# A change to a kernel

A Trainium2 kernel in Tile. Each change is traced through the code before it is run; then its result is given, and at the end why.

## The inputs

From the reference program:

~~~python
D_MODEL = 2048
BATCH = 1
SEQ = 256
DEPTH = 2
GRID_W = 64
CTX_LEN = 256
EPS = 1e-6
NA_HEADS = 16
NA_HEAD_DIM = 128
NA_WIDTH = NA_HEADS * NA_HEAD_DIM
NA_KH = 8
NA_KW = 16
SSD_HEAD_DIM = 64
SSD_WIDTH = D_MODEL
SSD_HEADS = SSD_WIDTH // SSD_HEAD_DIM
SSD_GROUPS = 8
SSD_HPG = SSD_HEADS // SSD_GROUPS
SSD_STATE = 128
SSD_CONV = 5
SSD_CHUNK = 128
SSD_XBC = SSD_WIDTH + 2 * SSD_GROUPS * SSD_STATE
SC_WIDTH = D_MODEL
SC_CONV = 3
MIX_WIDTH = NA_WIDTH + SSD_WIDTH
COL_Q = 0
COL_GATE_A = COL_Q + NA_WIDTH
COL_Z = COL_GATE_A + NA_WIDTH
COL_K = COL_Z + SSD_WIDTH
COL_V = COL_K + NA_WIDTH
COL_XBC = COL_V + NA_WIDTH
COL_DT = COL_XBC + SSD_XBC
EVEN_IN = COL_DT + 2 * SSD_HEADS
ODD_IN = 4 * SC_WIDTH
N_EVEN = (DEPTH + 1) // 2
N_ODD = DEPTH // 2
kernel_name = 'hybrid_natten_ssd_shortconv_dit'
_drawn_inputs = setup_inputs
def setup_inputs(seed: int = 0) -> dict:
    key = jax.random.key(seed)
    ks = jax.random.split(key, 21)
    nrm = jax.random.normal
    dt0 = jnp.exp(jax.random.uniform(ks[11], (N_EVEN, 2, SSD_HEADS), minval=float(np.log(1e-3)), maxval=float(np.log(1e-1))))
    return {
        'x': nrm(ks[0], (BATCH, SEQ, D_MODEL), jnp.float32),
        'c': nrm(ks[1], (BATCH, D_MODEL), jnp.float32),
        'ctx': nrm(ks[2], (BATCH, CTX_LEN, D_MODEL), jnp.float32),
        'c_ctx': nrm(ks[3], (D_MODEL,), jnp.float32),
        'ada_w': nrm(ks[4], (DEPTH, D_MODEL, 3 * D_MODEL), jnp.float32) * (0.5 * D_MODEL ** -0.5),
        'ada_b': nrm(ks[5], (DEPTH, 3 * D_MODEL), jnp.float32) * 0.02,
        'norm_g': 1.0 + 0.05 * nrm(ks[6], (DEPTH, D_MODEL), jnp.float32),
        'na_ssd_w_in': nrm(ks[7], (N_EVEN, D_MODEL, EVEN_IN), jnp.float32) * D_MODEL ** -0.5,
        'ssd_conv_w': nrm(ks[8], (N_EVEN, SSD_CONV, SSD_XBC), jnp.float32) * SSD_CONV ** -0.5,
        'ssd_conv_b': nrm(ks[9], (N_EVEN, SSD_XBC), jnp.float32) * 0.02,
        'ssd_a_log': jnp.log(jax.random.uniform(ks[10], (N_EVEN, 2, SSD_HEADS), minval=1.0, maxval=16.0)),
        'ssd_dt_bias': dt0 + jnp.log(-jnp.expm1(-dt0)),
        'ssd_d': 1.0 + 0.1 * nrm(ks[12], (N_EVEN, SSD_HEADS), jnp.float32),
        'ssd_norm_g': 1.0 + 0.05 * nrm(ks[13], (N_EVEN, SSD_WIDTH), jnp.float32),
        'q_norm_g': 1.0 + 0.05 * nrm(ks[14], (N_EVEN, NA_HEAD_DIM), jnp.float32),
        'k_norm_g': 1.0 + 0.05 * nrm(ks[15], (N_EVEN, NA_HEAD_DIM), jnp.float32),
        'na_rpb': nrm(ks[16], (N_EVEN, NA_HEADS, 2 * NA_KH - 1, 2 * NA_KW - 1), jnp.float32) * 0.1,
        'na_ssd_w_out': nrm(ks[17], (N_EVEN, MIX_WIDTH, D_MODEL), jnp.float32) * MIX_WIDTH ** -0.5,
        'sc_w_in': nrm(ks[18], (N_ODD, D_MODEL, ODD_IN), jnp.float32) * D_MODEL ** -0.5,
        'sc_conv_w': nrm(ks[19], (N_ODD, SC_CONV, SC_WIDTH), jnp.float32) * SC_CONV ** -0.5,
        'sc_w_out': nrm(ks[20], (N_ODD, SC_WIDTH, D_MODEL), jnp.float32) * SC_WIDTH ** -0.5,
    }
def setup_inputs(seed=0):
    import zlib
    import numpy as np
    out = dict(_drawn_inputs(seed))
    spreads = {}
    factors = {'ctx': 3.036,
     'ssd_conv_b': 8.0,
     'ssd_d': 7.602,
     'ssd_norm_g': 4.706,
     'q_norm_g': 8.0,
     'k_norm_g': 8.0,
     'na_rpb': 64.0}
    for name, (base, spread) in spreads.items():
        noise = np.random.default_rng([zlib.crc32(name.encode()), seed]).standard_normal(out[name].shape)
        drawn = base * np.exp(spread * noise) if base else spread * noise
        out[name] = jnp.asarray(drawn.astype(out[name].dtype))
    for name, factor in factors.items():
        out[name] = (out[name] * factor).astype(out[name].dtype)
    return out
~~~

## The kernel

This version passes the check below. Parts that the changes do not touch are left out, as marked.

~~~python
from collections import defaultdict, deque
from contextlib import ExitStack
import concourse.bass as bass
import concourse.tile as tile
from concourse import mybir
from concourse._compat import with_exitstack
F32 = mybir.dt.float32
F32R = mybir.dt.float32r
AF = mybir.ActivationFunctionType
ALU = mybir.AluOpType
AX = mybir.AxisListType
D = 2048
# ... lines 13 to 25 left out
for _name, _w in (("ident", 128), ("sel", 2), ("mhalf", 16), ("mid", 16), ("strip", 384), ("mask", 64)):
# ... lines 27 to 29 left out
class Plan:
    NAMES = {"PE": "PE", "DVE": "DVE", "Activation": "ACT", "Pool": "POOL", "SP": "SP"}
    RATE = 270.0
    def __init__(self):
        self.t = dict.fromkeys(("PE", "DVE", "ACT", "POOL", "SP"), 0.0)
# ... lines 35 to 37 left out
    def keys(self, ap):
        a, n = ap.ap, ap.tensor.name
        if type(ap.tensor).__name__ == "Tile" and not n.startswith("dram"):
            lo = ap.offset % a[0][0] if a[0][0] else ap.offset
# ... lines 42 to 45 left out
        hi = ap.offset + sum(abs(s) * (c - 1) for s, c in a)
        return [(n, u) for u in range(ap.offset // 256, hi // 256 + 1)]
    def ready(self, aps):
        return max((self.w[k] for a in aps for k in self.keys(a)), default=0.0)
# ... lines 50 to 55 left out
    def cost(self, e, op, i, ins, outs):
        n = max(self.size(a) for a in ins + outs)
        if e == "PE":
# ... lines 59 to 80 left out
    def add(self, b):
# ... lines 82 to 89 left out
        for k in ko:
            s = max(s, 0.0 if e == "PE" else self.w[k] + 60, self.r[k] + 60)
# ... lines 92 to 120 left out
def kernel_body(ctx: ExitStack, tc, x, cx, ada0, w0, adaT, w_in, w_out, sc_in, sc_out, rpb, small, const,
                       strict, rows, scr, out):
    nc = tc.nc
    PS = bass.MemoryType.PSUM
    sb = ctx.enter_context(tc.tile_pool(name="sb", bufs=1))
    pj = ctx.enter_context(tc.tile_pool(name="pj", bufs=1, space=PS))
    dr = ctx.enter_context(tc.tile_pool(name="dr", bufs=1, space=bass.MemoryType.DRAM))
    ctx.enter_context(tc.manual_schedule())
    V, S, G, T, DMA = nc.vector, nc.scalar, nc.gpsimd, nc.tensor, nc.sync
    DMA2 = nc.scalar
    plan = Plan()
    E = plan.add
    def st(shape, tag, dt=F32, name=None):
        return sb.tile(list(shape), dt, tag=tag, name=name or tag, bufs=1)
    def drt(shape, name):
        return dr.tile(list(shape), F32, name="dram_" + name)
# ... lines 137 to 156 left out
    def take(pool):
        b = min(pool, key=lambda a: plan.last[a.tensor.name])
# ... lines 159 to 161 left out
    two = lambda ap: ap.rearrange("p (a b) -> p a b", a=2)
    four = lambda ap: ap.rearrange("p (a b) -> p a b", a=4)
    def mm(o, l, r, start, stop):
        E(T.matmul(o, l, r, start=start, stop=stop, skip_group_check=True))
# ... lines 166 to 206 left out
    def may(task, hor, isurg):
# ... lines 208 to 216 left out
        now, t = plan.t["PE"], plan.t["ACT" if eng == "AQ" else eng]
        rdy = plan.ready(aps)
        if eng == "AQ":
            return t <= now + hor and rdy <= t
        if hor < 2000 and nb and sorted(plan.last[b.tensor.name] for b in free_b)[nb - 1] + 3000 > now:
            return False
        if hor < 2000:
            rdy += 4000 if eng == "PE" else 2000 if eng == "DVE" else 0
        if eng == "PE":
            if nb:
                rdy = max(rdy, sorted(plan.last[b.tensor.name] for b in free_b)[nb - 1])
# ... lines 228 to 255 left out
    def force(ok, qs=(urgent, side)):
        pump()
        while not ok():
            best = None
            for q in qs:
                for task in list(q):
# ... lines 262 to 271 left out
                    else:
                        if len(free_b) < nb:
                            continue
                        when_ = max(plan.t["ACT" if eng == "AQ" else eng], plan.ready(f))
# ... lines 276 to 294 left out
    when = lambda f: ("if", f, 0)
    sm = st([128, NSMALL], "small")
    E(DMA2.dma_start(sm[:, :NFIRST], small[:, :NFIRST]))
    cs_ = st([128, NCONST], "const")
    E(DMA2.dma_start(cs_[:, :CFIRST], const[:, :CFIRST]))
    P_ = lambda n: sm[:, _off[n][0]:_off[n][1]]
    C_ = lambda n: cs_[:, _coff[n][0]:_coff[n][1]]
    ident, strip, mask, mid, mhalf = C_("ident"), C_("strip"), C_("mask"), C_("mid"), C_("mhalf")
# ... lines 303 to 305 left out
    RAW, HL = {}, {}
# ... lines 307 to 311 left out
    def issue():
        while (loads or later) and (free_r or (loads and callable(loads[0]))):
# ... lines 314 to 316 left out
            if later and (not loads or (ngem[0] < loads[0][7] and len(RAW) - ngem[0] >= 5 - loads[0][7])):
                kind, key, w, r0, nb, c0, n = later.popleft()
                ngem[0] += 1
            elif loads:
                kind, key, w, r0, nb, c0, n, _ = loads.popleft()
# ... lines 322 to 325 left out
            if w is ada0 or w is w0 or w is adaT:
                E(DMA.dma_start(raw, w[r0]))
            else:
                E(DMA.dma_start(v, w[r0:r0 + nb * 128, c0:c0 + n].rearrange("(b p) c -> p b c", p=128)))
            RAW[key] = (raw, v)
    nw = [0]
    room = [2]
    def weight(w, r0, nb, c0, n):
        loads.append(("w", nw[0], w, r0, nb, c0, n, room[0]))
# ... lines 335 to 340 left out
    def split():
        k = pos["split"]
        raw, v = RAW.pop(k)
# ... lines 344 to 363 left out
        E(V.tensor_tensor(out=Lo, in0=v, in1=H.bitcast(F32), op=ALU.subtract))
# ... lines 365 to 367 left out
    def lows_try():
        while lows and not hold[0] and plan.ready([lows[0][1]]) <= max(plan.t["PE"], plan.t["DVE"]) + 200:
            low_part()
    def split_half(b):
        raw, v = RAW[0]
        H, Lo = (w[0].rearrange("p (b c) -> p b c", b=2) for w in (WH, WL))
        E(S.copy(H[:, b], v[:, b]))
        def rest():
            E(V.tensor_tensor(out=Lo[:, b], in0=v[:, b], in1=H[:, b].bitcast(F32), op=ALU.subtract))
            if b:
                RAW.pop(0)
# ... lines 379 to 384 left out
    def splits_try():
# ... lines 386 to 388 left out
        while free_w and pos["split"] in RAW:
            if plan.ready([RAW[pos["split"]][1]]) > max(plan.t["PE"], plan.t["ACT"]) + 300:
# ... lines 391 to 393 left out
    def use(ahead=0):
        k = pos["use"] + ahead
        while pos["split"] <= k:
            while pos["split"] not in RAW:
                issue()
                if pos["split"] not in RAW:
                    force(lambda: pos["split"] in RAW, (urgent, side, back))
# ... lines 401 to 420 left out
    def q_proj(w, c0, nc_, rows=D):
        room[0] = 2 if w is w_in and c0 >= COL_K else 1
        nb = 1024 // nc_
        for r0 in range(0, rows, nb * 128):
            if w is w_in and (COL_G <= c0 < COL_K or COL_C <= c0 < COL_DT):
                shifted.add(nw[0])
            weight(w, r0, nb, c0, nc_)
# ... lines 428 to 430 left out
    def later_loads():
        started[0] = True
        free_r[:] = [a for a in free_r if a.tensor.name not in spare_names]
        for q, blocks in enumerate(GEM):
            for h in range(2):
                for m in blocks:
                    later.append(("g", ("gem", m, h), adaT, 2 * m + h, 1, 0, 1024))
# ... lines 438 to 442 left out
    E(V.scalar_tensor_tensor(out=cth, in0=cth, scalar=1.0, in1=sm[:, 0:32], op0=ALU.add, op1=ALU.mult))
    csil = st([128, 32], "csil")
    E(V.tensor_scalar(out=csil, in0=cth, scalar1=0.5, scalar2=None, op0=ALU.mult))
# ... lines 446 to 454 left out
    loads.append(lambda: E(DMA.dma_start(sm[:, NFIRST:], small[:, NFIRST:])))
    loads.append(lambda: E(DMA.dma_start(cs_[:, CFIRST:], const[:, CFIRST:])))
# ... lines 457 to 482 left out
    for r0 in (0, 1024):
        weight(w_in, r0, 8, COL_DT, 64)
# ... lines 485 to 501 left out
    def rstd(o, s, n, eps, w):
        E(V.tensor_scalar(out=o, in0=s, scalar1=1.0 / n, scalar2=eps, op0=ALU.mult, op1=ALU.add))
        E(G.tensor_tensor(out=o, in0=o, in1=mhalf[:, :w], op=ALU.pow))
    XS = {}
    ssq = st([128, 16], "ssq")
    def x_load(t):
        src = x if t < 2 else cx
        r0 = (t % 2) * 128
        xt = xrow[t] if t < 2 else st([128, D], ("KT", "KL")[t % 2], name=f"x{t}")
        for q in range(0, 4, 2):
            E(DMA.dma_start(xt[:, q * 512:(q + 2) * 512], src[r0:r0 + 128, q * 512:(q + 2) * 512]))
# ... lines 513 to 517 left out
    E(V.tensor_scalar(out=bs1, in0=P_("ab0")[:, 16:32], scalar1=1.0, scalar2=None, op0=ALU.add))
    xnT = [st([128, 512], ("Bl", "Cl")[kb] if kb < 2 else f"hL{kb}", name=f"xm{kb}") for kb in range(KB)]
    rx = st([128, 4], "rx")
    def x_norm(t):
        yield when(lambda: 4 * t + 3 in XS and (t < 2 or ("h", 0, 0) in got))
# ... lines 523 to 533 left out
        E(V.tensor_reduce(out=rx[:, t:t + 1], in_=ssq[:, 4 * t:4 * t + 4], axis=AX.X, op=ALU.add))
# ... lines 535 to 542 left out
    def x_pair(k2, ts):
        yield W_("PE", *[XS[4 * t + k2 // 2] for t in ts], nb=1)
# ... lines 545 to 611 left out
    def ada_gen():
        bc = lambda ap: ap.unsqueeze(2).to_broadcast([128, 2, 2])
        for j in range(8):
            k2 = slice(2 * j, 2 * j + 2)
            for part, dst in ((0, A0), (1, S0)):
                if part and j in DOTS:
                    yield when(lambda: ("S", j) in got)
                    continue
                ps = None
                for q in range(4):
                    key = ("ada", j, part, q)
                    w_ = 2 if j == 0 else 4
                    if q % w_ == 0:
                        ks = [("ada", j, part, q + i) for i in range(w_)]
                        yield when(lambda: all(k in RAW for k in ks))
                        yield W_("PE", *[RAW[k][1] for k in ks], nb=0 if ps is not None else 1)
                    if ps is None:
                        ps = bank()
                    raw, v = RAW.pop(key)
# ... lines 631 to 637 left out
                yield W_("PE", Rt)
# ... lines 639 to 643 left out
                E(V.tensor_reduce(out=p2, in_=ps[:, 256:].rearrange("p (b g c) -> p b c g", b=2, c=32)[:, :, 0:2, :],
                                  axis=AX.X, op=ALU.add))
# ... lines 646 to 651 left out
            for ts in ((0, 1), (2,), (3,)) if j == 0 else ((0, 1, 2, 3),):
                yield when(lambda: all(("xm", t, j) in got for t in ts))
# ... lines 654 to 656 left out
                for kb in (2 * j, 2 * j + 1):
                    if j:
                        yield when(lambda: need[0] >= j or plan.t["DVE"] <= plan.t["PE"] + 600)
# ... lines 660 to 693 left out
    def part_gen(j, key, t, o, p):
        yield when(lambda: j == 0 or ("part", j - 1, key, t) in got)
# ... lines 696 to 702 left out
    mrow, crow = drt([2, D], "mrow"), drt([2, D], "crow")
# ... lines 704 to 708 left out
    def rows_out(col, dst, n=16):
        yield W_("PE", col, nb=1)
# ... lines 711 to 716 left out
        E(DMA2.dma_start(dst, rowt[:n, :]))
    in_rows = lambda r: r.rearrange("(b c) -> b c", c=128)
    def dot_gen():
        yield when(lambda: "crow" in got and all(("xm", t, 7) in got for t in (2, 3)) and need[0] >= 2)
        full = []
        for c in range(2):
            yield W_("SP", crow)
            full.append(st([128, D], ("KT", "KL")[c], name=f"full{c}"))
            E(DMA.dma_start(full[c], crow[c].partition_broadcast(128)))
        part_ = statk.rearrange("p (b c h) -> p b c h", b=4, c=2)
        for j in DOTS:
            for q in range(4):
                yield when(lambda: ("dot", j, q) in RAW)
                raw = RAW["dot", j, q][0]
                yield when(lambda: need[0] >= j or plan.ready([raw]) + 2000 <= plan.t["DVE"])
                for c, o in enumerate((csb, raw)):
                    yield W_("DVE", raw, full[c])
                    E(V.tensor_tensor_reduce(out=o, in0=raw, in1=full[c][:, (q % 2) * 1024:(q % 2) * 1024 + 1024], scale=1.0,
                                             scalar=0.0, op0=ALU.mult, op1=ALU.add,
                                             accum_out=part_[:, q // 2, c, q % 2:q % 2 + 1]))
                RAW.pop(("dot", j, q))
                give_raw(raw)
                issue()
            k2 = slice(2 * j, 2 * j + 2)
            yield W_("DVE", statk)
            S_ = S0[:, k2, :]
# ... lines 743 to 748 stand in the diff
        yield when(lambda: ("S", DOTS[-1]) in got)
        for q, blocks in enumerate(GEM):
            for h in range(2):
# ... lines 752 to 761 stand in the diff
                    issue()
            yield W_("DVE", gp)
            p2 = lambda lo, n: (gp[:, 0, lo:lo + n], gp[:, 1, lo:lo + n])
            if q == 1:
                a, b = p2(16, 32)
                o = M1.rearrange("p r b -> p (r b)")
                E(V.tensor_tensor(out=o, in0=a, in1=b, op=ALU.add))
                E(V.tensor_tensor(out=o, in0=o, in1=P_("ab1")[:, 0:32], op=ALU.add))
            else:
                a, b = p2(0 if q == 0 else 48, 16)
                E(V.tensor_tensor(out=a, in0=a, in1=b, op=ALU.add))
                E(V.tensor_tensor(out=a, in0=a, in1=P_("ab0" if q == 0 else "ab1")[:, 32:48], op=ALU.add))
                yield from rows_out(a, in_rows(mrow[q // 2]))
            n_back[0] = (3, 11.5, 15)[q]
    spawn(back, gemv_gen())
    hold[0] = True
    spawn(urgent, x_gen(0), 1)
    spawn(urgent, ada_gen(), 2, 1)
    spawn(urgent, x_gen(1), 1)
    spawn(side, dot_gen())
    psQ = None
    def rows_(j, key, t, ps, HLo, first, last):
# ... lines 784 to 800 left out
    for j in range(8):
        need[0] = j
        if j == 1:
            plan.RATE = 360.0
# ... lines 805 to 828 left out
            for k in range(3):
                used()
            psB0 = banks(2)
            b_part(j)
        else:
            for key in "KVQ":
                HLo = use()
                for t in range(2 if key == "Q" else 4):
                    if key == "Q":
                        rows_(j, key, t, psQ[t], HLo, False, j == 7)
                    else:
                        kv(j, key, t, HLo)
                used()
            b_part(j)
    force(lambda: all(("part", 7, key, t) in got for key in "KV" for t in range(4)), (urgent,))
    plan.RATE = Plan.RATE
    KT, KL = st([128, 4, 512], "KT", F32R), st([128, 4, 512], "KL", F32R)
    cwh = st([128, 160], "cwh")
    E(V.tensor_scalar(out=cwh, in0=P_("cw"), scalar1=0.5, scalar2=None, op0=ALU.mult))
    cbh = st([128, 32], "cbh")
    E(V.tensor_scalar(out=cbh, in0=P_("cb"), scalar1=0.5, scalar2=None, op0=ALU.mult))
    st([128, 48], "scwh")
    gqk = st([128, 1], "gqk")
# ... lines 852 to 858 stand in the diff
    def put_mix(i, o):
        if free_rows[0] > i % 16:
            yield W_("ACT", o)
            hl = st([128, 2, 256], f"hH{i}" if i < 16 else f"hL{i - 16}", F32R, name=f"mix{i}")
            E(S.copy(hl[:, 0], o))
            yield W_("DVE", hl[:, 0])
            E(V.tensor_tensor(out=hl[:, 1], in0=o, in1=hl[:, 0].bitcast(F32), op=ALU.subtract))
            mH[i] = hl
            give(free_h, o)
            return
        yield W_("AQ", o)
        E(DMA2.dma_start(mixd[i], o))
        give(free_h, o)
        written.add(i)
    written = set()
    attn = [0]
    def turn_v(t):
        for r in range(2):
            yield W_("SP", Vt[:, t, :])
            E(DMA.dma_start(vd.rearrange("(c r) n -> c r n", r=4)[:, 2 * t + r, :], Vt[64 * r:64 * r + 64, t, :]))
    def turned_v(a):
        yield W_("SP", vd)
        E(DMA.dma_start(Vt[:, 0:2, :], vd.rearrange("(t p) n -> p t n", p=128)))
# ... lines 882 to 886 left out
    def kq_gen(key, a, ps, nt, stat, dst, low, banked):
# ... lines 888 to 906 left out
        yield when(lambda: not (attn[0] < 8 * (a if key else 0)))
        for hp in (0, 2):
            yield W_("PE", kns[0], kns[1], nb=1)
# ... lines 910 to 915 left out
            hh = slice(hp, hp + 2)
            if key == "K":
# ... lines 918 to 920 left out
                dh_, dl_ = (x_[:, hh, :].rearrange("p h (k c) -> p h k c", k=4)[:, :, 0::3, :] for x_ in (dst, low))
                E(S.copy(dh_, i))
                yield W_("DVE", dst[:, hh, :])
                E(V.tensor_tensor(out=dl_, in0=i, in1=dh_.bitcast(F32), op=ALU.subtract))
            else:
                if hp:
                    give(free_t, kns[0], kns[1])
                i, dh_, dl_ = pt, dst[:, hh, :].rearrange("p h c -> p (h c)"), low[:, hh, :].rearrange("p h c -> p (h c)")
                E(S.mul(dh_, i, gqk))
                yield W_("DVE", dst[:, hh, :])
                E(V.scalar_tensor_tensor(out=dl_, in0=i, scalar=gqk, in1=dh_.bitcast(F32), op0=ALU.mult, op1=ALU.subtract))
            give(free_b, pt)
        for t in range(2, nt):
            yield W_("PE", kns[t], nb=1)
# ... lines 935 to 945 left out
    def v_gen(a, ps):
        yield when(lambda: not (attn[0] < 8 * a))
# ... lines 948 to 950 left out
            E(V.tensor_copy(Vt[:, t, :], ps[t]) if on_dve else S.copy(Vt[:, t, :], ps[t]))
            give(free_b, ps[t])
            if t == 1:
                for k in range(2):
                    yield from turn_v(k)
        yield from turned_v(a)
    def silu2_gen(key, a, ps, dst, ok):
        yield when(lambda: ok())
        for b in range(2):
            yield W_("ACT", ps[b])
            th = tmp()
            E(S.activation(th, ps[b], AF.Tanh, scale=0.5))
            yield W_("DVE", th)
            E(V.scalar_tensor_tensor(out=dst[:, 2 * b:2 * b + 2, :].rearrange("p b c -> p (b c)"), in0=th, scalar=1.0,
                                     in1=ps[b], op0=ALU.add, op1=ALU.mult))
            give(free_t, th)
            give(free_b, ps[b])
        got.add((key, a))
    BLOCKS = ((1, 2, slice(0, 256)), (2, 3, slice(0, 256)), (0, 0, slice(0, 160)), (3, 1, slice(96, 256)))
    PHL, VHL = [], [st([128, 4, 128], f"V{k}", F32R) for k in "HL"]
    s4s = [st([128, 8], f"s4_{k}") for k in range(4)]
    def head_gen(a, h):
        hd = 4 * a + h
# ... lines 974 to 984 stand in the diff
        sps = {}
        span = lambda qt: slice(96 * qt, 96 * qt + 416)
        def score(qt):
            ps = bank()
            o = slice(qt * 128, (qt + 1) * 128)
            k_ = span(qt)
            mm(ps[:, :416], QT[:, h, o], KT[:, h, k_], True, False)
            mm(ps[:, :416], QT[:, h, o], KL[:, h, k_], False, False)
            mm(ps[:, :416], QL[:, h, o], KT[:, h, k_], False, True)
            return ps
        def top(qt, ps):
# ... lines 996 to 1002 stand in the diff
            give(free_b, ps)
            E(V.tensor_scalar(out=s4[:, 2 + qt:3 + qt], in0=s4[:, qt:qt + 1], scalar1=-1.0, scalar2=None, op0=ALU.mult))
            yield W_("ACT", sp, s4)
            E(S.activation(sc, sc, AF.Exp, bias=s4[:, 2 + qt:3 + qt], scale=1.0, accum_out=s4[:, 4 + qt:5 + qt]))
        def scale_(qt):
            sp = sps[qt]
            E(V.reciprocal(s4[:, 6 + qt:7 + qt], s4[:, 4 + qt:5 + qt]))
            parts = ((sp[:, 0:416], sp[:, 0:416]),) if qt == 0 else ((sps[0][:, 480:512], sp[:, 96:128]),
                                                                      (sp[:, 128:512], sp[:, 128:512]))
            for o_, i_ in parts:
                E(V.tensor_scalar(out=o_, in0=i_, scalar1=s4[:, 6 + qt:7 + qt], scalar2=0.5, op0=ALU.mult, op1=ALU.mult))
        def trans(qt):
            pt = bank()
            for kt in range(3 if qt == 0 else 4):
                i_ = sps[0][:, 384:512] if qt and kt == 0 else sps[qt][:, kt * 128:(kt + 1) * 128]
                turn(pt[:, kt * 128:(kt + 1) * 128], i_)
            if qt:
                give(free_t, *[sps[k] for k in range(2)])
            return pt
        def parts_(ap, qt):
            f = ap.rearrange("p a b -> p (a b)")
            if qt == 0:
                return [(ap[:, 0:3, 0:128], slice(0, 384), 3)]
            edge = bass.AP(tensor=f.tensor, offset=f[:, 128:].offset, ap=[f.ap[0], [736, 2], [1, 32]])
            return [(ap[:, 1:4, 128:256], slice(128, 512), 3), (edge, None, 2)]
        def of(pt, sl, n):
            if sl is None:
                return bass.AP(tensor=pt.tensor, offset=pt.offset, ap=[pt.ap[0], [96, 2], [1, 32]])
            return pt[:, sl].rearrange("p (a b) -> p a b", a=n)
        yield when(lambda: ("K", a) in got and ("Q", a) in got)
        yield ("grow", 2, 0)
        yield W_("PE", KL[:, h, :], QL[:, h, :], nb=1)
# ... lines 1035 to 1037 left out
        yield W_("PE", nb=1)
# ... lines 1039 to 1045 left out
        yield when(lambda: hd < 1 or ("pv", hd - 1) in got)
# ... lines 1047 to 1050 left out
        for qt in range(2):
            yield W_("PE", sps[qt], nb=1)
            pt = trans(qt)
            yield W_("ACT", pt)
            hs_, ls_ = parts_(PH, qt), parts_(PL, qt)
            for o_, sl, n in hs_:
                E(S.copy(o_, of(pt, sl, n)))
            yield W_("DVE", *[o_ for o_, _, _ in hs_])
            for (o_, sl, n), (l_, _, _) in zip(hs_, ls_):
                E(V.tensor_tensor(out=l_, in0=of(pt, sl, n), in1=o_.bitcast(F32), op=ALU.subtract))
            give(free_b, pt)
        yield ("cap", 0, 0)
        yield when(lambda: ("V", a) in got and ("G", a) in got)
        yield ("grow", 0, 1)
        yield W_("ACT", Vt)
        VH, VL = VHL
        vh = Vt[:, :, h * 128:(h + 1) * 128]
        E(S.copy(VH, vh))
        yield W_("DVE", VH)
        E(V.tensor_tensor(out=VL, in0=vh, in1=VH.bitcast(F32), op=ALU.subtract))
        yield W_("PE", PL, VL, nb=1)
        po = bank()
        for i, (kt, vt, q_) in enumerate(BLOCKS):
            mm(two(po)[:, :, q_], VH[:, vt], PHL_[:, :, kt, q_], i == 0, False)
            mm(po[:, q_], VL[:, vt], PH[:, kt, q_], False, i == 3)
        got.add(("pv", hd))
        yield W_("ACT", po)
        o = half()
        rows4 = lambda ap: ap.rearrange("p (r c) -> p r c", r=4)
        cols4 = lambda ap: ap.rearrange("p (c r) -> p r c", r=4)
        E(S.copy(rows4(o), cols4(po[:, 256:])))
        yield W_("DVE", o)
        E(V.tensor_tensor(out=rows4(o), in0=cols4(po[:, :256]), in1=rows4(o), op=ALU.add))
        give(free_b, po)
        E(V.tensor_tensor(out=o, in0=o, in1=gt[:, h, :], op=ALU.mult))
        attn[0] += 2
# ... lines 1087 to 1093 stand in the diff
        tt, rw = tmp(), half()
        E(DMA.dma_start(rw[:, :128], rows[0].partition_broadcast(128)))
        yield W_("ACT", ps)
        E(S.copy(tt, ps))
        give(free_b, ps)
        yield W_("PE", tt, nb=1)
        pt = bank()
        for t in range(4):
            turn(pt[:, t * 128:(t + 1) * 128], tt[:, t * 128:(t + 1) * 128])
        yield W_("ACT", pt)
        vm, s2m = half(), half()
        vf, s2 = vm, s2m
        e, s = tt[:, :256], tt[:, 256:]
        v4 = four(vm)
        p4 = four(pt)
        E(S.copy(v4, p4[:, :, 64:]))
        yield W_("DVE", vm)
        E(V.tensor_tensor(out=v4, in0=p4[:, :, :64], in1=v4, op=ALU.add))
        give(free_b, pt)
        E(V.tensor_tensor(out=v4, in0=v4, in1=per(rw[:, :64]), op=ALU.add))
        yield W_("ACT", vm)
        E(S.activation(rw[:, 64:128], rw[:, 64:128], AF.Exp))
        E(S.activation(e, vf, AF.Abs))
        E(S.activation(e, e, AF.Exp, scale=-1.0))
        yield W_("DVE", tt)
        E(V.tensor_scalar(out=s, in0=e, scalar1=2.0, scalar2=None, op0=ALU.add))
        E(V.reciprocal(s, s))
        yield W_("DVE", tt)
        E(V.tensor_tensor(out=s, in0=s, in1=e, op=ALU.mult))
        E(V.tensor_tensor(out=s2, in0=s, in1=s, op=ALU.mult))
        E(V.tensor_scalar(out=e, in0=s2, scalar1=1.0 / 17, scalar2=None, op0=ALU.mult))
# ... lines 1125 to 1128 left out
        E(V.scalar_tensor_tensor(out=e, in0=e, scalar=1.0, in1=s, op0=ALU.add, op1=ALU.mult))
        E(V.tensor_scalar(out=vf, in0=vf, scalar1=0.0, scalar2=None, op0=ALU.max))
        E(V.scalar_tensor_tensor(out=vf, in0=e, scalar=2.0, in1=vf, op0=ALU.mult, op1=ALU.add))
        E(V.scalar_tensor_tensor(out=four(s2m), in0=v4, scalar=-1.0, in1=per(rw[:, 64:128]), op0=ALU.mult, op1=ALU.mult))
        dtm, dam, ha, hm = v4, four(s2m), s2m, vm
        E(V.tensor_copy(dtl, dtm[:, 0:2, :]))
        sS = rw
        yield W_("SP", s2m)
        E(DMA.dma_start(two(sS), strict))
        yield W_("PE", ha, sS, nb=1)
        pb = bank()
        pc = pb.rearrange("p (t c) -> p t c", t=8)
        sS2 = two(sS)
        mm(pc[:, 0:2, f], U, dam[:, 0:2, f], True, True)
        mm(pc[:, 0:2, b], L, dam[:, 0:2, b], False, True)
        for i, d_, lo in ((0, f, 0), (1, b, 1)):
            mm(pc[:, 2, d_], sS2[:, i, :], dam[:, lo, d_], False, True)
        t0 = plan.t["PE"]
        yield when(lambda: plan.t["PE"] > t0 + 2500)
        for i, d_ in ((0, f), (1, b)):
            mm(pc[:, 4:6, d_], sS2[:, i, :], dam[:, 2:4, d_], False, True)
        for d_, o, q in ((f, slice(3, 5), slice(0, 4, 3)), (b, slice(3, 6, 2), slice(1, 3))):
            mm(pc[:, o, d_], ONES, dam[:, q, d_], False, True)
        yield W_("DVE", pb)
        E(V.tensor_copy(csl, pc[:, 0:2, :]))
        E(V.tensor_scalar(out=ncs, in0=csl, scalar1=-1.0, scalar2=None, op0=ALU.mult))
        E(S.activation(wl, pc[:, 2, :], AF.Exp))
        E(S.activation(ebc, pc[:, 3, :], AF.Exp))
        E(S.activation(wst, pc[:, 4:6, :], AF.Exp))
        give(free_b, pb)
        E(V.tensor_tensor(out=wl[:, f], in0=wl[:, f], in1=dtm[:, 0, f], op=ALU.mult))
        E(V.tensor_tensor(out=wl[:, b], in0=wl[:, b], in1=dtm[:, 1, b], op=ALU.mult))
        E(V.tensor_tensor(out=wst, in0=wst, in1=dtm[:, 2:4, :], op=ALU.mult))
        give(free_h, hm, ha, sS)
        yield W_("PE", csl, nb=1)
        pr = bank()
        for t in range(2):
            turn(pr[:64, t * 128:(t + 1) * 128], csl[:, t, :])
        rw = tt
        yield W_("DVE", pr)
        E(V.tensor_copy(rw[:64, 0:256], pr[:64, :256]))
        yield W_("ACT", rw[:64, 0:256])
# ... lines 1171 to 1178 stand in the diff
        p3 = ps.rearrange("p (s t) -> p s t", s=nseg)
        yield W_("ACT", ps)
        E(S.activation(acc_, p3, AF.Identity, bias=cbh[:, ch:ch + 1], scale=cwh[:, 64 + ch:64 + ch + 1]))
        for k in (0, 1, 3, 4):
            yield W_("DVE", acc_)
            s = k - 2
            do = acc_[:, :, max(0, -s):256 - max(0, s)]
            di = p3[:, :, max(0, s):256 - max(0, -s)]
            E(V.scalar_tensor_tensor(out=do, in0=di, scalar=cwh[:, 32 * k + ch:32 * k + ch + 1], in1=do, op0=ALU.mult,
                                     op1=ALU.add))
        yield W_("ACT", acc_)
        E(S.activation(th, acc_, AF.Tanh))
        yield W_("DVE", th)
    def conv_end(acc_, th, o):
        E(V.scalar_tensor_tensor(out=o, in0=th, scalar=1.0, in1=acc_, op0=ALU.add, op1=ALU.mult))
    ssd_done = [0]
    Btm = [None]
    def make_b(s, ps):
        bts = []
        for i in range(2):
            bt, th = tmp(), tmp()
            b3, t3 = two(bt), two(th)
            yield from conv(ps[i], 16 + 2 * s + i, 2, b3, t3)
            if i == 0:
                yield when(lambda: not (ssd_done[0] < 2 * s))
# ... lines 1204 to 1207 left out
            bts.append(bt)
        for i in range(2):
            b3 = two(bts[i])
            yield W_("PE", bts[i], nb=1)
# ... lines 1212 to 1221 left out
    def make_c(s, ps):
        yield when(lambda: not (ssd_done[0] < 2 * s))
# ... lines 1224 to 1231 left out
    def make_x(s, gi, ps):
        xf = []
        for b in range(2):
            xt, th = tmp(), tmp()
            yield from conv(ps[b], 4 * s + 2 * gi + b, 2, two(xt), two(th))
            give(free_b, ps[b])
            conv_end(two(xt), two(th), two(xt))
# ... lines 1239 to 1241 left out
        yield when(lambda: ("B", s) in got and ("C", s) in got and "dt" in got and ssd_done[0] >= 2 * s)
        yield ("grow", 5, 0)
        if True:
            g = 2 * s + gi
            xw, xwl = [tmp(), tmp()], tmp()
            for b in range(2):
                i = 2 * gi + b
                yield W_("PE", xf[b], nb=1)
# ... lines 1250 to 1257 left out
                sub = lambda q: two(q)[:, :, b * 128:(b + 1) * 128].rearrange("p d (h c) -> p d h c", h=2)
# ... lines 1259 to 1265 left out
            yield W_("PE", xw[0], xw[1], nb=1)
            ph = bank()
            for t in range(2):
                mm(ph, Btm[0][:, gi, t, :], xw[t], t == 0, t == 1)
            give(free_t, *xw)
            h0t = tmp()
            yield W_("ACT", ph)
            E(S.copy(h0t, ph))
            give(free_b, ph)
            yield W_("PE", xwl, nb=1)
            p1 = bank()
            for d_ in range(2):
                mm(p1[:, d_ * 256:(d_ + 1) * 256], Btm[0][:, gi, 2 + d_, :], xwl[:, d_ * 256:(d_ + 1) * 256], d_ == 0, True)
            give(free_t, xwl)
            h1t = tmp()
            yield W_("DVE", p1, h0t)
            for d_ in range(2):
                E(V.tensor_tensor(out=h1t[:, d_ * 256:(d_ + 1) * 256].rearrange("p (h c) -> p h c", h=4),
                                  in0=h0t[:, d_ * 256:(d_ + 1) * 256].rearrange("p (h c) -> p h c", h=4),
                                  in1=ebc[:, d_ * 32 + 4 * g:d_ * 32 + 4 * g + 4].unsqueeze(2).to_broadcast([128, 4, 64]),
                                  op=ALU.mult))
            E(V.tensor_tensor(out=h1t, in0=p1, in1=h1t, op=ALU.add))
            give(free_b, p1)
            for b in range(2):
                i = 2 * gi + b
# ... lines 1291 to 1299 stand in the diff
                    for c in range(2):
                        hs = h0t if c == d_ else h1t
                        mm(pin[:, d_ * 256 + c * 128:d_ * 256 + (c + 1) * 128], hs[:, d_ * 256 + b * 128:d_ * 256 + (b + 1) * 128],
                           Cl[:, gi, c * 128:(c + 1) * 128], d_ == 0 and c == 0, True)
                yield W_("DVE", pin, Et)
                E(V.tensor_tensor(out=Et, in0=pin, in1=Et, op=ALU.mult))
                give(free_b, pin)
                yield W_("DVE", Et)
                E(V.scalar_tensor_tensor(out=yi[:, i, :], in0=xf[b][:, 0:256], scalar=dcol[:, 4 * s + i:4 * s + i + 1],
                                         in1=Et[:, 0:256], op0=ALU.mult, op1=ALU.add))
                E(V.tensor_tensor(out=yi[:, i, :], in0=yi[:, i, :], in1=Et[:, 256:512], op=ALU.add))
                give(free_t, Et, xf[b])
            give(free_t, h0t, h1t)
        got.add(("X", s, gi))
    def group_gen(s, gi):
        g = 2 * s + gi
        yield when(lambda: all(k in got for k in (("X", s, 0), ("X", s, 1), ("Z", s))))
        yield W_("PE", Bl, Cl, nb=1)
        pcb = bank()
        for c in range(2):
            cc = slice(c * 128, (c + 1) * 128)
            mm(pcb[:, cc], Bl[:, gi, cc], Cl[:, gi, cc], c == 0, True)
        CB = tmp()
        yield W_("DVE", pcb)
        bc = lambda ap: ap.unsqueeze(1).to_broadcast([128, 2, 128])
        for k, m in ((0, U), (1, L)):
            E(V.tensor_tensor(out=two(CB[:, k * 256:(k + 1) * 256]), in0=two(pcb[:, :256]), in1=bc(m), op=ALU.mult))
        give(free_b, pcb)
        ys, sqs, Ds, both_rows = [], [], [], []
        for b in range(2):
            yield W_("SP", csr)
# ... lines 1331 to 1338 stand in the diff
                rw = rows[hh]
                Dm, M = rw[:, 0:256], rw[:, 256:512]
                yield W_("ACT", rw)
                for c in range(2):
                    cc = slice(c * 128, (c + 1) * 128)
                    E(S.activation(M[:, cc], M[:, cc], AF.Identity, bias=ncs[:, c, 32 + h:33 + h], scale=1.0))
                yield W_("DVE", M)
                for c in range(2):
                    cc = slice(c * 128, (c + 1) * 128)
                    E(V.scalar_tensor_tensor(out=Dm[:, cc], in0=Dm[:, cc], scalar=csl[:, c, h:h + 1], in1=M[:, cc],
                                             op0=ALU.subtract, op1=ALU.min))
                yield W_("ACT", Dm)
                E(S.activation(Dm, Dm, AF.Exp))
                for c in range(2):
                    cc = slice(c * 128, (c + 1) * 128)
                    E(S.activation(M[:, cc], CB[:, 256 + c * 128:256 + (c + 1) * 128], AF.Copy,
                                   scale=dtl[:, c, 32 + h:33 + h]))
                yield W_("DVE", M)
                for c in range(2):
                    cc = slice(c * 128, (c + 1) * 128)
                    E(V.scalar_tensor_tensor(out=M[:, cc], in0=CB[:, cc], scalar=dtl[:, c, h:h + 1], in1=M[:, cc],
                                             op0=ALU.mult, op1=ALU.add))
                yield W_("DVE", M, Dm)
                o = rows[0][:, hh * 256:hh * 256 + 256]
# ... lines 1363 to 1368 left out
        yield W_("PE", Ds[3], nb=1)
        py = bank()
        for b in range(2):
            for c in range(2):
                for hh in range(2):
                    c0 = (2 * gi + b) * 128 + hh * 64
                    mm(py[64 * hh:64 * hh + 64, b * 256 + c * 128:b * 256 + (c + 1) * 128], xtm[:, c, c0:c0 + 64],
                       Ds[2 * b + hh][:, c * 128:(c + 1) * 128], b == 0 and c == 0, True)
# ... lines 1377 to 1391 left out
        E(V.tensor_tensor(out=sqs[0], in0=sqs[0], in1=sqs[1], op=ALU.add))
        give(free_h, sqs[1])
        yield ("cap", 0, 3)
        yield W_("PE", sqs[0], nb=1)
# ... lines 1396 to 1402 left out
        E(V.tensor_scalar(out=r2, in0=pst[:, 0:2], scalar1=1.0 / 256, scalar2=4 * EPS, op0=ALU.mult, op1=ALU.add))
        give(free_b, pst)
        E(G.tensor_tensor(out=r2, in0=r2, in1=mhalf[:, :2], op=ALU.pow))
        yield W_("PE", r2, nb=1)
# ... lines 1407 to 1423 left out
    def do_g(a, nxt, leave=False):
        psG = banks(2)
        proj(512, 256, psG, nxt, leave)
        spawn(urgent, silu2_gen("G", a, psG, gt, lambda: attn[0] >= 8 * a and (a or ("K", 0) in got)), 1)
# ... lines 1428 to 1449 left out
    for k in range(2):
        W, _ = use()
# ... lines 1452 to 1486 left out
    def mix_gen(ip):
        pair = (2 * ip, 2 * ip + 1)
        yield when(lambda: all(i in written or mH[i] is not None for i in pair) and free_rows[0] > (2 * ip + 1) % 16)
# ... lines 1490 to 1495 left out
        m3 = two(mx)
        E(DMA2.dma_start(m3[:, :n], mixd[i0:i0 + n].rearrange("b p c -> p b c")))
# ... lines 1498 to 1516 left out
    def res_gen(k, c0, ps):
        cols = slice(c0, c0 + 512)
        yield when(lambda: n_back[0] >= 3)
        yield W_("SP", mrow[0:1])
        g2 = []
        for t in range(2):
            yield when(lambda: at[0] >= 9 + 3 * t or k in passed)
            gb, xr = tmp(), tmp()
            E(DMA.dma_start(gb, mrow[0, cols].partition_broadcast(128)))
            E(DMA.dma_start(xr, x[t * 128:(t + 1) * 128, cols]))
            g2.append((gb, xr))
        for t in range(2):
            gb, xr = g2[t]
            yield when(lambda: x1 and (k in passed or ("rows", k, t) in got) and (k < 3 or t == 0 or "first" in got))
# ... lines 1531 to 1550 left out
    def turn_gen():
        yield when(lambda: n_back[0] >= 11.5 and attn[0] == 32 and ssd_done[0] == 8)
# ... lines 1553 to 1556 left out
        E(V.scalar_tensor_tensor(out=A1, in0=M1[:, 1], scalar=1.0, in1=P_("g1"), op0=ALU.add, op1=ALU.mult))
        for kp in range(0, KB, 2):
            yield when(lambda: ("x1", kp // 4) in got and (kp < 8 or len(passed) == 4))
            yield W_("PE", x1[0][:, kp * 128:(kp + 2) * 128], x1[1][:, kp * 128:(kp + 2) * 128], nb=1)
# ... lines 1561 to 1564 left out
            if kp == 14:
                yield when(lambda: ("h1", 7, 0) in got)
# ... lines 1567 to 1577 left out
    def norm_gen():
        yield when(lambda: all(("sq", k, 1) in got for k in range(3)))
        yield W_("DVE", ss1)
        E(V.tensor_reduce(out=s3, in_=ss1[:, :, 0:3], axis=AX.X, op=ALU.add))
        E(V.tensor_scalar(out=s3, in0=s3, scalar1=D * EPS, scalar2=None, op0=ALU.add))
        rb = []
        hls = {}
        def factor(t):
            yield when(lambda: ("sq", 3, t) in got)
# ... lines 1587 to 1591 left out
            E(G.tensor_tensor(out=r, in0=r, in1=mhalf[:, :1], op=ALU.pow))
        def ahead():
            if free_w and pos["split"] in RAW:
# ... lines 1595 to 1606 left out
        def spread(t):
            r = r1[:, t:t + 1]
            yield W_("PE", r, nb=0 if t else 1)
# ... lines 1610 to 1629 left out
        def pair(kp):
            yield when(lambda: ("turn", kp + 1) in got)
# ... lines 1632 to 1653 left out
        yield when(lambda: ("sq", 3, 1) in got)
# ... lines 1655 to 1691 left out
    for ns in ((0, 512), (1024,), (1536,)):
        pss = [banks(2) for n in ns]
        for ip in range(16):
# ... lines 1695 to 1702 left out
            if hold[0]:
# ... lines 1704 to 1709 left out
                if free_w and pos["split"] in RAW:
# ... lines 1711 to 1751 left out
    ud = [drt([258, 512], f"u{i}") for i in range(4)]
# ... lines 1753 to 1755 left out
    def ordered(k, gen):
        yield when(lambda: seq[0] == k)
# ... lines 1758 to 1764 left out
    def over(rows_, b):
        yield W_("PE", *rows_, nb=1)
# ... lines 1767 to 1778 left out
    def hv_gen(i, ps):
# ... lines 1780 to 1787 left out
        if i == 0:
            E(V.memset(wr[0][:2], 0.0))
            yield W_("SP", wr[0])
            for d in ud:
                z = d[0:1, :]
                E(DMA.dma_start(bass.AP(tensor=z.tensor, offset=z.offset, ap=[[257 * 512, 2], [1, 512]]), wr[0][:2]))
        yield W_("SP", *u, *wr)
        for t in range(2):
            E(DMA.dma_start(ud[i][1 + 128 * t:129 + 128 * t, :], u[t]))
        for k in range(3):
            E(DMA.dma_start(wr[k], scr[k, i * 512:(i + 1) * 512].partition_broadcast(128)))
        for t in range(2):
            yield W_("SP", *cg, ud[i])
            for k in range(2):
                E(DMA.dma_start(cg[k], ud[i][128 * t + 2 * k:128 * t + 2 * k + 128, :]))
# ... lines 1803 to 1856 left out
    def fin_gen(n, ps):
        cols = slice(n * 512, (n + 1) * 512)
        yield when(lambda: n_back[0] >= 15)
        gb, o = tmp(), tmp()
        yield W_("SP", mrow[1:2])
        E(DMA.dma_start(gb, mrow[1, cols].partition_broadcast(128)))
        for t in range(2):
            if t:
                o = tmp()
            yield when(lambda: n < 3 or (3, t) in at)
# ... lines 1867 to 1871 left out
            E(DMA.dma_start(out[t * 128:(t + 1) * 128, cols], o))
# ... lines 1873 to 1890 left out
        at.append((3, t))
        pump()
    force(lambda: not urgent, (urgent,))
_INS = ['x', 'cx', 'ada0', 'w0', 'adaT', 'w_in', 'w_out', 'sc_in', 'sc_out', 'rpb', 'small', 'const', 'strict', 'rows', 'scr']
def kernel(**inputs):
    import numpy as np
    import concourse.bacc as bacc
    from concourse.bass_utils import run_bass_kernel_spmd
    f = lambda n: np.asarray(inputs[n])
    chan = lambda v: np.asarray(v).reshape(-1, 128).T
    def col(v):
        o = np.zeros((128, 1), np.float32)
        o[:v.size, 0] = v.ravel()
        return o
    small = np.concatenate([
        chan(f('c')), chan(f('c_ctx')), chan(f('norm_g')[0]), chan(f('ada_b')[0]), chan(f('norm_g')[1]), chan(f('ada_b')[1]),
        chan(f('ssd_conv_w')[0]), chan(f('ssd_conv_b')[0]), chan(f('ssd_norm_g')[0]), col(f('q_norm_g')), col(f('k_norm_g')),
        chan(f('sc_conv_w')[0]), col(f('ssd_dt_bias')), col(f('ssd_a_log')),
        chan(np.repeat(f('ssd_d')[0], 64))], axis=1)
    j = np.arange(128)
    qc, kc = j // 4 + 32 * np.arange(2)[:, None], np.arange(64)
    start = np.clip(qc - 8, 0, 48)[:, :, None]
    ok = np.where((kc >= start) & (kc < start + 16), 0, -1e30).astype(np.float32)
# ... lines 1914 to 1920 stand in the diff
    const = np.concatenate([
        np.eye(128, dtype=np.float32), one((j[:, None] % 32) == np.arange(2)[None]), np.full((128, 16), -0.5, np.float32),
        ok[0, :, 32:40], ok[1, :, 24:32], le, o, le.T, ok[0, :, :32], ok[1, :, 32:]], axis=1)
    strict = np.stack([lt.T, lt], axis=1)
    ada0 = np.stack([f('ada_w')[0][q * 512:(q + 1) * 512, b + j * 256:b + j * 256 + 256].reshape(4, 128, 256).transpose(1, 0, 2)
                     for j in range(8) for b in (2048, 0) for q in range(4)]).reshape(64, 128, 1024)
    w0 = np.stack([f('na_ssd_w_in')[0][j * 256:j * 256 + 256, c:c + 512].reshape(2, 128, 512).transpose(1, 0, 2)
                   for j in range(8) for c in (COL_K, COL_V, COL_Q)]).reshape(24, 128, 1024)
    for j in (4, 5, 7):
        for q in range(4):
            k0, c0 = (q % 2) * 1024, j * 256 + (q // 2) * 128
            ada0[8 * j + 4 + q] = f('ada_w')[0][k0:k0 + 1024, c0:c0 + 128].T
    adaT = np.concatenate([f('ada_w')[0][:, 4096:], f('ada_w')[1]], axis=1).reshape(2, 1024, 64, 128).transpose(2, 0, 3, 1)
    adaT = adaT.reshape(128, 128, 1024)
    arr = {
        'x': f('x')[0], 'cx': f('ctx')[0], 'ada0': ada0, 'w0': w0, 'adaT': adaT, 'w_in': f('na_ssd_w_in')[0],
        'w_out': f('na_ssd_w_out')[0], 'sc_in': f('sc_w_in')[0], 'sc_out': f('sc_w_out')[0], 'rpb': table,
        'small': small, 'const': const, 'strict': strict,
        'rows': np.concatenate([f('ssd_dt_bias')[0].reshape(1, 64), f('ssd_a_log')[0].reshape(1, 64)], axis=1),
        'scr': f('sc_conv_w')[0]}
    nc = bacc.Bacc("TRN2", target_bir_lowering=False, num_devices=1, dynamic_dma_scratch_size=1024)
    arrays, args = {}, []
    for n in _INS:
        a = np.ascontiguousarray(arr[n])
# ... lines 1945 to 1950 left out
    return r.results[0]["out_0"].reshape(1, 256, D)
~~~

## The check

Each version is built for the chip and then run in the instruction-level simulator with its race detector on. The run must end, and the outputs must be finite and agree with the reference within bounds. A version can fail by a data race, a semaphore race, a deadlock, NaN or inf, wrong values, a read of memory that it has not written, or a refusal by the build. The simulator fills memory that was never written with NaN and refuses most reads of bytes that still belong to an earlier tile. Tile gives a tile its slot at its first write; tiles of one tag take their slots in the order in which the code first writes them, while other ready work may be reordered; a deadlock over slots is found when the kernel is built. The race detector takes semaphore waits and drains, with what follows from them, as order. Queue order serves between TensorE's matmuls and transposes, except in the row-tile case below; on another engine it does not order a compute instruction's write after an earlier compute instruction's read, whatever the distance. It also counts as data races, when nothing orders them, two engines on one PSUM bank and 32-partition quadrant, reads included; two matmuls from different row tiles of one tiling mode into one bank and quadrant; and two Pool instructions in which different Q7 cores both read or both write the same 16 partitions, the cores being counted from each operand's start partition. A wait on an engine's compute instruction covers its earlier compute instructions. Most reads of SBUF or PSUM bytes last written under another tensor's name are refused, padding included.

## Change 1, to the kernel above

~~~diff
--- before.py
+++ after.py
@@ -743,6 +743,7 @@
             E(V.tensor_reduce(out=S_, in_=part_[:, 0:2], axis=AX.X, op=ALU.add))
             E(V.tensor_tensor(out=S_, in0=S_, in1=P_("ab0")[:, k2].unsqueeze(2).to_broadcast([128, 2, 2]), op=ALU.add))
             got.add(("S", j))
+    n_dot = [0]
     def gemv_gen():
         yield from rows_out(csil, crow.rearrange("r (b c) -> (r b) c", c=128), 32)
         got.add("crow")
@@ -752,10 +753,11 @@
                 yield W_("SP", crow, csb)
                 E(DMA.dma_start(csb, crow[0, h * 1024:(h + 1) * 1024].partition_broadcast(128)))
                 for m in blocks:
-                    yield when(lambda: ("gem", m, h) in RAW and plan.ready([RAW["gem", m, h][0]]) + 1500 <= plan.t["DVE"])
+                    yield when(lambda: ("gem", m, h) in RAW and (n_dot[0] < plan.t["PE"] / 9600.0 - 22 or plan.ready([RAW["gem", m, h][0]]) + 1500 <= plan.t["DVE"]))
                     yield W_("DVE", RAW["gem", m, h][0], csb)
                     raw, _ = RAW.pop(("gem", m, h))
                     ngem[0] -= 1
+                    n_dot[0] += 1
                     E(V.tensor_tensor_reduce(out=raw, in0=raw, in1=csb, scale=1.0, scalar=0.0, op0=ALU.mult, op1=ALU.add,
                                              accum_out=gp[:, h, m:m + 1]))
                     give_raw(raw)
@@ -852,7 +854,7 @@
     E(V.scalar_tensor_tensor(out=gqk, in0=P_("qg"), scalar=float(128 ** -0.5), in1=P_("kg"), op0=ALU.mult, op1=ALU.mult))
     vd = drt([256, 512], "vd")
     for b_ in bias:
-        E(G.memset(b_.rearrange("p a b -> p (a b)")[:, 128:544], 0.0))
+        E(G.memset(b_.rearrange("p a b -> p (a b)")[:, 128:608], 0.0))
     dcol = P_("dcol")
     mixd = drt([32, 128, 256], "mixd")
     mH = [None] * 32
@@ -974,11 +976,10 @@
         bt, s4 = bias[hd % 2], s4s[hd % 4]
         yield when(lambda: hd < 2 or ("pv", hd - 2) in got)
         yield W_("SP")
-        bf = bt.rearrange("p a b -> p (a b)")[:, :672]
-        for o_, c_, n_ in ((0, 0, 128), (304, 128, 64), (544, 192, 128)):
-            E(DMA.dma_start(bf[:, o_:o_ + n_], rpb[hd, :, c_:c_ + n_]))
+        bf = bt.rearrange("p a b -> p (a b)")[:, :736]
+        E(DMA.dma_start(bass.AP(tensor=bf.tensor, offset=bf.offset, ap=[bf.ap[0], [304, 3], [1, 128]]), rpb[hd]))
         yield W_("DVE", bt)
-        for o_, m_ in ((0, mask[:, 0:32]), (304, mid), (544, mask[:, 32:64])):
+        for o_, m_ in ((0, mask[:, 0:32]), (304, mid), (608, mask[:, 32:64])):
             n_ = m_.shape[-1]
             bv = bf[:, o_:o_ + 4 * n_].rearrange("p (c r) -> p c r", r=4)
             E(V.tensor_tensor(out=bv, in0=bv, in1=m_.unsqueeze(2).to_broadcast([128, n_, 4]), op=ALU.add))
@@ -996,7 +997,7 @@
             sp = sps[qt] = tmp()
             if qt == 0:
                 E(V.memset(sp[:, 416:480], 0.0))
-            b_ = bass.AP(tensor=bf.tensor, offset=bf[:, 336 * qt:].offset, ap=[bf.ap[0], [128, 2], [1, 208]])
+            b_ = bass.AP(tensor=bf.tensor, offset=bf[:, 336 * qt:].offset, ap=[bf.ap[0], [128 + 64 * qt, 2], [1, 208]])
             sc = sp[:, span(qt)]
             E(V.tensor_tensor_reduce(out=two(sc), in0=two(ps[:, :416]), in1=b_, scale=1.0,
                                      scalar=-3.0e38, op0=ALU.add, op1=ALU.max, accum_out=s4[:, qt:qt + 1]))
@@ -1087,7 +1088,7 @@
         yield from put_mix(hd, o)
     dtl, csl, wst, wl = st([128, 2, 64], "dtl"), st([128, 2, 64], "csl"), st([128, 2, 64], "wst"), st([128, 64], "wl")
     ncs, ebc = st([128, 2, 64], "ncs"), st([128, 64], "ebc")
-    csr, exr = drt([64, 256], "csr"), drt([64, 256], "exr")
+    csr, exr = drt([32, 2, 256], "csr"), drt([32, 2, 256], "exr")
     def dt_gen(ps):
         f, b = slice(0, 32), slice(32, 64)
         per = lambda ap: ap.unsqueeze(1).to_broadcast([128, 4, 64])
@@ -1171,8 +1172,10 @@
         E(S.activation(rw[:64, 256:512], pr[:64, :256], AF.Exp))
         give(free_b, pr)
         yield W_("AQ", rw)
-        E(DMA2.dma_start(csr, rw[:64, 0:256]))
-        E(DMA2.dma_start(exr, rw[:64, 256:512]))
+        for d_ in range(2):
+            E(DMA2.dma_start(csr[:, d_, :], rw[32 * d_:32 * d_ + 32, 0:256]))
+        for d_ in range(2):
+            E(DMA2.dma_start(exr[:, d_, :], rw[32 * d_:32 * d_ + 32, 256:512]))
         give(free_t, rw)
         got.add("dt")
     def conv(ps, ch, nseg, acc_, th):
@@ -1291,9 +1294,8 @@
                 yield W_("SP", exr)
                 Et = tmp()
                 for hh in range(2):
-                    e0 = exr[4 * g + 2 * b + hh, :]
-                    E(DMA.dma_start(two(Et)[64 * hh:64 * hh + 64],
-                                    bass.AP(tensor=e0.tensor, offset=e0.offset, ap=[[0, 64], [32 * 256, 2], [1, 256]])))
+                    e0 = exr[4 * g + 2 * b + hh]
+                    E(DMA.dma_start(Et[64 * hh:64 * hh + 64], e0.rearrange("d t -> (d t)").partition_broadcast(64)))
                 yield W_("PE", h1t, nb=1)
                 pin = bank()
                 for d_ in range(2):
@@ -1331,8 +1333,8 @@
             rows = []
             for hh in range(2):
                 rw = tmp()
-                r0 = csr[4 * g + 2 * b + hh, :]
-                E(DMA.dma_start(two(rw), bass.AP(tensor=r0.tensor, offset=r0.offset, ap=[[0, 128], [32 * 256, 2], [1, 256]])))
+                r0 = csr[4 * g + 2 * b + hh]
+                E(DMA.dma_start(rw, r0.rearrange("d t -> (d t)").partition_broadcast(128)))
                 rows.append(rw)
             for hh in range(2):
                 h = 4 * g + 2 * b + hh
@@ -1914,7 +1916,8 @@
     kr, qr = np.arange(4), j % 4
     pick = lambda q, cols: f('na_rpb')[0][:, (kr - qr[:, None] + 7)[:, None, :],
                                           (np.clip(cols - qc[q][:, None], -15, 15) + 15)[:, :, None]].reshape(16, 128, -1)
-    table = np.concatenate([pick(0, kc[:32]), pick(0, kc[32:40]), pick(1, kc[24:32]), pick(1, kc[32:])], axis=2)
+    table = np.concatenate([pick(0, kc[:32]), pick(0, kc[32:40]), pick(1, kc[24:32]), np.zeros((16, 128, 64), np.float32),
+                            pick(1, kc[32:])], axis=2).reshape(16, 128, 3, 128)
     one = lambda m: m.astype(np.float32)
     le, lt = one(j[:, None] <= j[None]), one(j[:, None] < j[None])
     o = np.ones((128, 128), np.float32)
~~~

### Trace

1. Hunks in order.
- a. New counter `n_dot = [0]`, Python state only.
- b. `gemv_gen`: the `when` gains an `or` term on `n_dot` and `plan.t["PE"]`, and `n_dot[0] += 1` follows. Touches the issue order of DVE work on `RAW`, `csb`, `gp`.
- c. Pool memset of each `bias` tile: flat columns `128:544` become `128:608`.
- d. `head_gen`: `bf` goes from `:672` to `:736`; three DMAs become one with AP `[bf.ap[0], [304, 3], [1, 128]]` from `rpb[hd]`; the third mask offset moves 544 to 608.
- e. `top`: the step of `b_` becomes `128 + 64 * qt`.
- f. DRAM tiles `csr`, `exr`: `[64, 256]` become `[32, 2, 256]`.
- g. `dt_gen`: two stores become four on the ACT queue, from partitions `32*d_:32*d_+32` of `rw`.
- h, i. Loads of `Et` and `rw` use `partition_broadcast` of one flat row.
- j. Host `table`: 64 zero columns inserted, reshaped to `(16, 128, 3, 128)`.

2. Hunks a, b. Can the entry be popped before it exists? The condition still opens with `("gem", m, h) in RAW and (...)`, so `RAW.pop` finds its key. With `n_dot[0] = 0` the new term holds once `plan.t["PE"] > 22 * 9600 = 211200`; with `n_dot[0] = 10`, past 307200. An `or` only makes the condition true sooner, so the new term cannot make this `when` block. The `tensor_tensor_reduce` reads `raw`, written by the DMA in `issue`, which is emitted before `RAW[key]` is set; the write is traced first and Tile derives the wait from tile accesses. `csb` is also the `out=o` of `dot_gen`; `gemv_gen` begins this loop only after `("S", DOTS[-1]) in got`, an unchanged line. Earlier `give_raw` moves loads earlier within an existing pool. The data dependencies stay intact.

3. Does the bias tile hold 736 columns? The allocation of `bias` is left out. The passing code reads `b_` for `qt = 1` at offset 336, step 128, run 208: columns 336..543 and 464..671, which matches `:672`. That cut, applied to a flattened `"p a b"` view, shows a tile at least 672 wide and suggests a wider one, since no cut is needed on an exact fit. The new bounds are memset 608, DMA `2*304 + 128 = 736`, mask `608 + 4*32 = 736`, the last two equal to the new cut. The printed lines show no width below 736, so this stays an open risk without a finding.

4. Old layout per bias tile. Table columns: `pick(0, kc[:32])` 128, `pick(0, kc[32:40])` 32, `pick(1, kc[24:32])` 32, `pick(1, kc[32:])` 128, total 320. They land at 0..127, 304..367 and 544..671. `mid` is 16 wide, so the mask add covers 304..367. Zeros from the memset stand at 128..303 and 368..543.
For `qt = 0`, `b_` gives columns 0..207 then 128..335: 128 local, 80 + 176 = 256 zeros for the context keys, 32 local (304..335).
For `qt = 1`: 336..543 then 464..671: 32 local, 176 + 80 = 256 zeros, 128 local.

5. New layout. Table: 128 + 32 + 32 + 64 + 128 = 384 = 3 × 128, so the reshape fits. Chunk 0 is `pick(0, kc[:32])`, chunk 1 is the two 32-column picks plus 64 zeros, chunk 2 is `pick(1, kc[32:])`. The DMA writes chunk k at `304*k`: 0..127, 304..431, 608..735. The three runs do not overlap, so no element is named twice, which the Trainium skill's "DMA: Bandwidth & Descriptors" forbids; the later dims step 304 and 1 within the partition row. Source shape `[128, 3, 128]` equals the destination's. Columns 368..431 receive zeros on every head, the value the memset left there. Zeros therefore stand at 128..303 and 368..607.

6. The reads of `b_` after hunk e.
`qt = 0`: step 128, columns 0..207 and 128..335, as before; head 0, a middle head 7 and head 15 all see fresh local values at 0..127 and 304..335 and zeros between.
`qt = 1`: step 192, offset 336: 336..543, then 528..735. First run: 336..367 local, 368..543 zeros (176). Second run: 528..607 zeros (80), 608..735 local with `mask[:, 32:64]` added at 608. The sequence of 416 values equals the old one. Is every byte read written under the tile's name? The union of memset 128..607 and DMA 0..127, 304..431, 608..735 covers 0..735 without a gap.

7. Ordering around the bias tile. The DMA overlaps the memset at 304..431 (before: 304..367), a write after a write on the same tile, traced in program order since the memset precedes the heads. Reuse by head `hd + 2` writes columns that head `hd` read in `top`; `when(hd < 2 or ("pv", hd - 2) in got)` places the DMA after those reads in the trace, and Tile tracks write after read. The mask add runs in place on 0..127, 304..367, 608..735, each rewritten by the next DMA, so masks do not pile up. The removed DMAs carried no hand-written waits; the single DMA covers all bytes the mask adds read. The two memsets on Pool each write all 128 partitions from partition 0 of separate tiles, with only the width changed, so each core keeps its own partitions.

8. Hunks f, g. `rw[:64, 0:256]` holds direction `d` and head `h` on partition `32*d + h` (`f = slice(0, 32)`, `b = slice(32, 64)`). `csr[:, d_, :]` is `[32, 256]` with row step 512; `d_ = 0` takes partitions 0..31, `d_ = 1` takes 32..63. So `csr[h, d, t] = rw[32*d + h, t]`, and likewise `exr` from columns 256..511. The two stores interleave in 256-element runs and share no byte. Together they fill 32 × 2 × 256 = 16384 elements, the whole tile. `give(free_t, rw)` still follows all four, so a later writer of `rw` is traced after them.

9. Hunks h, i. Old read: offset `row*256`, AP `[32*256, 2], [1, 256]`, giving rows `h` and `h + 32`. New read: `exr[h]` flattened to 512 contiguous elements, `d = 0` then `d = 1`, the same values. Index `4*g + 2*b + hh`: first 0, middle `g = 3, b = 1, hh = 0` gives 14, last `g = 7, b = 1, hh = 1` gives 31, inside 32. `Et[64*hh:64*hh+64]` is `[64, 512]`, as `Et[:, 256:512]` indicates, and `rw` is `[128, 512]` with `Dm, M = rw[:, 0:256], rw[:, 256:512]` keeping forward and backward in place. A repeating source is allowed by the same skill page. The stores go by ACT and the loads by SP, and that page gives no order between DMAs by queue; the order comes from Tile's read-after-write tracking on the DRAM tiles, with `"dt" in got` putting the loads after the stores in the trace. Each load now needs both stores, and its range of 512 elements overlaps both.

10. Weighing. Values, coverage and ordering close in steps 2 and 4 to 9. No SBUF or PSUM allocation is changed in the diff. The riskiest new access is the strided DMA reaching column 735 of the bias tile; its layout is closed by step `128 + 64 * qt` and memset `128:608`, and its bound rests on an allocation that is left out. A narrower tile would give a refusal or an out-of-bounds access; the reordering from hunk b is a smaller risk. The forecast is a pass.

Verdict before the run: it passes the check (chance of passing: 85 in 100).

### Result

The version passed the check. It also gave the right result on a Trainium2 chip.

## Why change 1 passed

A near version read memory that it had not written, or went out of bounds:

~~~text
RuntimeError: Attempt to read data for sbuf tensor bias0_158 (id: 69) accessed memory that's partially uninitialized
~~~

From that version to this one:

~~~diff
--- before.py
+++ after.py
@@ -855,5 +855,5 @@
     vd = drt([256, 512], "vd")
     for b_ in bias:
-        E(G.memset(b_.rearrange("p a b -> p (a b)")[:, 128:544], 0.0))
+        E(G.memset(b_.rearrange("p a b -> p (a b)")[:, 128:608], 0.0))
     dcol = P_("dcol")
     mixd = drt([32, 128, 256], "mixd")
~~~

The most fragile place is the zero gap in the bias tile. The single DMA with `[304, 3], [1, 128]` writes flat columns 0..127, 304..431 and 608..735. In `top`, for `qt = 1`, `b_` has offset 336, step `128 + 64 * qt` = 192 and run 208, so it reads 336..543 and 528..735. Columns 544..607 lie in that read and have one writer, `G.memset(...[:, 128:608], 0.0)`.

The near version kept `128:544` and left those 64 columns unwritten. Its message calls `bias0_158` "partially uninitialized". It names no instruction; the reader is likely the `tensor_tensor_reduce` with `in1=b_`, because the mask adds read 0..127, 304..367 and 608..735, all written by the DMA. Before the change `128:544` was enough: the third DMA, `(544, 192, 128)`, began at 544, and the read with step 128 ended at 671.

The rule comes from the check and the message: for most reads, this one included, every byte read must first be written under that tile's name. The column counts come from the code. On a chip the near version would add stale bytes to 64 score columns of `qt = 1` (not run). This version's chip run gave the right result.

The trace in hindsight. Step 6 decided it: the reads 336..543 and 528..735 were set against the union of memset 128..607 and the three DMA runs, which covers 0..735. 

Step 3 rested on the left-out allocation of `bias` and guessed a tile wider than 672; the pass settles that it holds at least 736 columns. Step 9 inferred the 512-column width of `tmp()` from its uses, since its definition is left out. The reordering from `n_dot`, kept as a smaller risk in step 10, raised no race or deadlock in this run.

To carry over. When a change moves a DMA's destination offset or the step of a hand-built read pattern in a tile whose gaps are zeroed once by a memset, list the columns read for each index value and check that the memset and DMA ranges together cover all of them.
